# A change to a kernel

A Trainium2 kernel in raw Bass. Each change is traced through the code before it is run; then its result is given, and at the end why.

## The inputs

From the reference program:

~~~python
D_MODEL = 1024
BATCH = 1
SEQ = 128
DEPTH = 1
DEC_BATCH = 1
DEC_SEQ = 512
PAST_LEN = 128
GRID_W = 64
MIX_W = D_MODEL
LRU_W = MIX_W // 2
LRU_BLOCKS = 8
LRU_BS = LRU_W // LRU_BLOCKS
LRU_CONV = 4
LRU_PAD_L = 2
LRU_PAD_R = 1
RGLRU_C = 8.0
GLA_W = MIX_W - LRU_W
GLA_HEADS = 4
GLA_DV = GLA_W // GLA_HEADS
GLA_DK = GLA_DV // 2
GLA_QK = GLA_HEADS * GLA_DK
GLA_RANK = 16
GLA_TAU = 16.0
GLA_CHUNK = 64
N_GROUPS = 4
EXP_PER_GROUP = 4
N_EXPERTS = N_GROUPS * EXP_PER_GROUP
TOP_K_IN_GROUP = 2
D_EXPERT = 256
EPS = 1e-6
IN_SIZES = (LRU_W, LRU_W, GLA_QK, GLA_QK, GLA_W, GLA_W, 2 * GLA_RANK)
IN_SPLITS = tuple(int(s) for s in np.cumsum(IN_SIZES)[:-1])
IN_COLS = int(sum(IN_SIZES))
kernel_name = "hybrid_lru_gla_hmoe_diffusion_step"
~~~

The reference program's inputs, by name, type and shape:

~~~text
x_prompt: float32 [1, 128, 1024]
x_sample: float32 [1, 512, 1024]
state_lru: float32 [1, 1, 2, 512]
state_gla: float32 [1, 1, 2, 4, 64, 128]
c: float32 [1, 1024]
c_ctx: float32 [1024]
ada_w: float32 [1, 1024, 6144]
ada_b: float32 [1, 6144]
norm1_g: float32 [1, 1024]
w_in: float32 [1, 1024, 2592]
conv_w: float32 [1, 4, 512]
conv_b: float32 [1, 512]
lru_wr: float32 [1, 2, 8, 64, 64]
lru_br: float32 [1, 2, 512]
lru_wi: float32 [1, 2, 8, 64, 64]
lru_bi: float32 [1, 2, 512]
lru_lam: float32 [1, 2, 512]
gla_wg: float32 [1, 2, 16, 256]
gla_bg: float32 [1, 2, 256]
gla_norm_g: float32 [1, 128]
w_out: float32 [1, 1024, 1024]
norm2_g: float32 [1, 1024]
router_gw: float32 [1, 1024, 4]
router_gb: float32 [1, 4]
router_ew: float32 [1, 1024, 16]
router_eb: float32 [1, 16]
exp_w13: float32 [1, 16, 1024, 512]
exp_w2: float32 [1, 16, 256, 1024]
final_g: float32 [1024]
~~~

## The kernel

This version passes the check below. Parts that the changes do not touch are left out, as marked.

~~~python
from contextlib import ExitStack
import concourse.bass as bass
from concourse import mybir
F32 = mybir.dt.float32
I32 = mybir.dt.int32
U32 = mybir.dt.uint32
ALU = mybir.AluOpType
ACT = mybir.ActivationFunctionType
AX = mybir.AxisListType
P = 128
EPS = 1e-6
GRID_W = 64
CHUNK = 64
RGLRU_C = 8.0
GLA_TAU = 16.0
def hybrid_step(nc, x_prompt, x_sample, state_lru, state_gla, c, c_ctx, ada_w, ada_b, norm1_g, w_in,
# ... lines 17 to 19 left out
    D = x_sample.shape[2]
    NS = x_sample.shape[1]
    NP = x_prompt.shape[1]
    N = NS + NP
    KD = D // P
    NT = N // P
    ST = NS // P
    LW = lru_br.shape[2]
    LC = LW // P
    LB = lru_wr.shape[3]
    HEADS, DK, DV = state_gla.shape[3:]
# ... lines 31 to 34 left out
    SC = NS // CHUNK
    NG = router_gw.shape[2]
    NE = router_ew.shape[2]
# ... lines 38 to 45 stand in the diff
    assert (D, N, LC, QT, DV, NE, DC, NT) == (1024, 640, 4, 2, P, 16, 2, 5)
# ... lines 47 to 52 left out
    with ctx:
        def sb(name, shape, dt=F32):
            return ctx.enter_context(nc.sbuf_tensor(name, shape, dt))
        def sem(name):
            return ctx.enter_context(nc.semaphore(name))
        W_WORDS = KD * 512
# ... lines 59 to 65 left out
        TMPW = 12 * N + LC * XLP + LC * N + XLP + 16 * P
# ... lines 67 to 100 left out
        rows = [[tmp[:, 0:D], tmp[:, D:2 * D], tmp[:, 4 * N:4 * N + D], tmp[:, 4 * N + D:4 * N + 2 * D]],
# ... lines 102 to 106 left out
        e13 = [r1[:, 0:W_WORDS], wring[:, 1, :], wring[:, 2, :], tmp[:, o0:o0 + W_WORDS]]
        e13 = [w.rearrange("p (k f) -> p k f", k=KD) for w in e13]
        mix_flat = mixT[:, :, :].rearrange("p k n -> p (k n)")
        e2 = [vtok[:, 0:DC * D], wring[:, 0, 0:DC * D], wring[:, 0, DC * D:2 * DC * D], mix_flat[:, 0:DC * D]]
        e2 = [w.rearrange("p (k f) -> p k f", k=DC) for w in e2]
        junk = r1[:, :].rearrange("p (t d) -> p t d", t=NT)
        gx = mix_flat[:, DC * D:DC * D + 3 * D].rearrange("p (b d) -> p b d", b=3)
        xgT = tmp[:, 0:2 * D].rearrange("p (b k n) -> p b k n", b=2, k=KD)
        xr = xres[:, 0:3, :]
        ob = xres[:, 3:5, :]
# ... lines 117 to 123 stand in the diff
        NSM = 89
# ... lines 125 to 140 left out
        ones = sb("ones", [P, P])
        before = sb("before", [P, P])
# ... lines 143 to 149 left out
        dec = sb("dec", [P, 4, NC])
# ... lines 151 to 157 stand in the diff
            spaces[space][0] += a * b
            return tmp[:, lo:lo + a * b].rearrange("p (a b) -> p a b", a=a)
        sel_a = scratch_of(2 * NT, P, "mid").rearrange("p (i t) n -> p i t n", i=2)
# ... lines 161 to 165 left out
        at8 = scratch_of(2, 8).bitcast(U32)
        le8 = scratch_of(1, 8)[:, 0, :]
        r4 = scratch_of(5, NT * NG).rearrange("p a (t e) -> p a t e", t=NT)
# ... lines 169 to 178 stand in the diff
        ov_sel_a = tmp[:, 14 * N:14 * N + 2 * NT * P].rearrange("p (n q) -> p n q", n=2 * NT)
        ov_sel_b = tmp[:, 14 * N + 2 * NT * P:14 * N + 2 * NT * (P + 2 * NOV)].rearrange("p (n q) -> p n q", n=2 * NT)
        rt3 = scratch_of(4, 2 * NT)
        rt = sb("rt", [P, 8, NT])
# ... lines 183 to 199 stand in the diff
        ps = ctx.enter_context(nc.psum_tensor("ps", [P, 3, 1024], F32))
        ms = ctx.enter_context(nc.psum_tensor("ms", [P, 2, 512], F32))
# ... lines 202 to 323 left out
        back_out = [sem(f"back_out{i}") for i in range(3)]
        z_half = sem("z_half")
        z_sum = sem("z_sum")
        z_root = sem("z_root")
        normed = sem("normed")
        rows_done = [sem(f"rows_done{i}") for i in range(2)]
# ... lines 330 to 341 left out
        tables = sem("tables")
# ... lines 343 to 348 stand in the diff
        x_turned = sem("x_turned")
        first_turned = sem("first_turned")
        first_taken = sem("first_taken")
        x_taken = sem("x_taken")
        hid = sem("hid")
# ... lines 354 to 357 left out
        y_done = sem("y_done")
# ... lines 359 to 385 left out
        def wait_taken(eng, name):
            who, n = count(name)
            eng.wait_ge(took[who], n)
# ... lines 389 to 397 left out
        def _(sp):
# ... lines 399 to 472 left out
            for kind in range(4):
# ... lines 474 to 510 stand in the diff
                with sp.Fori(0, NOV) as i:
                    with sp.If(n_over > i):
                        e = sp.value_load(eidi[0:1, bass.ds(i, 1)], min_val=0, max_val=NE - 1)
                        sp.dma_start(e13[0], exp_w13[0, bass.ds(e, 1)].rearrange("a (k p) f -> p (a k) f", p=P)).then_inc(ov["w"], 16)
                        sp.dma_start(e2[0], exp_w2[0, bass.ds(e, 1)].rearrange("a (k p) f -> p (a k) f", p=P)).then_inc(ov["w"], 16)
# ... lines 516 to 520 left out
        def _(pool):
            n_chain = [0]
            def link(ins):
                n_chain[0] += 1
                ins.then_inc(pool_chain, 1)
                pool.wait_ge(pool_chain, n_chain[0])
# ... lines 527 to 529 left out
            nc.gpsimd.affine_select(out=ident[:, :], in_=ident[:, :], compare_op=ALU.not_equal, fill=1.0, base=0,
                                    pattern=[[-1, P]], channel_multiplier=1).then_inc(consts, 1)
# ... lines 532 to 540 left out
            nc.gpsimd.affine_select(out=before[:, :], in_=ones[:, :], compare_op=ALU.is_gt, fill=0.0, base=0,
                                    pattern=[[1, P]], channel_multiplier=-1)
            nc.gpsimd.affine_select(out=mask[:, 0, :], in_=ones[:, :], compare_op=ALU.is_ge, fill=0.0, base=0,
                                    pattern=[[1, P]], channel_multiplier=-1)
            link(nc.gpsimd.affine_select(out=mask[:, 1, :], in_=ones[:, :], compare_op=ALU.is_ge, fill=0.0, base=0,
                                         pattern=[[-1, P]], channel_multiplier=1))
# ... lines 547 to 553 stand in the diff
            link(nc.gpsimd.memset(gd[:, :], 1.0))
# ... lines 555 to 566 left out
            def rows_at(col):
# ... lines 568 to 603 stand in the diff
            gather(0)
            gather(1)
            gather(2)
# ... lines 607 to 626 stand in the diff
                all_landed()
# ... lines 628 to 648 left out
        def _(act):
            A = nc.scalar.activation
            n_chain = [0]
            def chain(ins):
                n_chain[0] += 1
                ins.then_inc(act_chain, 1)
# ... lines 655 to 879 left out
            def silu_of(u):
# ... lines 881 to 883 left out
                A(sact[:, u % 2, :], ms[:, u % 2, 0:DE], ACT.Silu).then_inc(silu, 1)
            act.wait_ge(x_turned, 1)
            A(xgT[:, 0, KD // 2:, :].rearrange("p k n -> p (k n)"), ps[:, 0, 512:D], ACT.Copy).then_inc(x_taken, 1)
            silu_of(0)
            def row_roots(u):
                for h in range(2):
                    act.wait_ge(z_half, 2 * u + h + 1)
# ... lines 891 to 904 stand in the diff
            with act.If(n_over > 0):
                with act.Fori(0, NOV) as i:
                    with act.If(n_over > i):
                        act.wait_ge(ov["hid"], i + 1)
                        A(sact[:, 0, :], ms[:, 0, 0:DE], ACT.Silu).then_inc(ov["silu"], 1)
# ... lines 910 to 917 left out
        def _(pe):
            mm = nc.tensor.matmul
# ... lines 920 to 1185 left out
            for t in range(NT):
                wait_taken(pe, f"oT{t}")
                start(f"mx{t}")
                mix(t, 0, range(0, 4))
# ... lines 1190 to 1195 stand in the diff
                if t == 0:
# ... lines 1197 to 1199 left out
                if t:
                    pe.wait_ge(router_ready, 1)
# ... lines 1202 to 1207 stand in the diff
                    turn_rows(t, 0)
# ... lines 1209 to 1212 left out
            table(NT - 2)
# ... lines 1214 to 1227 stand in the diff
                if u:
                    pe.wait_ge(x_taken, u)
                for k in range(KD):
                    i = nc.tensor.transpose(ps[:, 0, k * P:(k + 1) * P], gx[:, u % 3, k * P:(k + 1) * P], ident[:, :])
                    if u == 0 and k == KD // 2 - 1:
                        i.then_inc(first_turned, 1)
                i.then_inc(x_turned, 1)
            def hidden(u, ks):
                b = u % 2
                if u == 0:
# ... lines 1238 to 1250 stand in the diff
                b = u % 2
# ... lines 1252 to 1256 left out
                i.then_inc(a_turned, 1)
# ... lines 1258 to 1281 stand in the diff
            n_over = pe.value_load(eidi[0:1, NOV:NOV + 1], min_val=0, max_val=NOV)
# ... lines 1283 to 1312 left out
        def _(dve):
            V = nc.vector
            tt_, ts_, stt = V.tensor_tensor, V.tensor_scalar, V.scalar_tensor_tensor
            n_chain = [0]
            def chain(ins):
                n_chain[0] += 1
                ins.then_inc(dve_chain, 1)
            def settle():
                dve.wait_ge(dve_chain, n_chain[0])
            def link(ins):
                chain(ins)
                settle()
# ... lines 1325 to 1337 left out
                V.tensor_reduce(dst, src, AX.X, ALU.add).then_inc(took["D"], 1)
# ... lines 1339 to 1359 left out
                V.tensor_copy(hT[:, k, :], ready(f"xT{k}")[:, 0:N]).then_inc(took["D"], 1)
# ... lines 1361 to 1620 left out
            def by_group(ap):
                return ap.rearrange("p (g e) -> p g e", g=NG)
            def choose(t):
# ... lines 1624 to 1637 left out
                link(V.tensor_reduce(le8[:, 0:EG], oh_scr[:, 0, t, :].rearrange("p (g e) -> p e g", g=NG), AX.X, ALU.add))
# ... lines 1639 to 1656 stand in the diff
                link(tt_(oh_scr[:, :, t, :], r16[:, 0:2, t, :], rk, ALU.mult))
                mine = rank.rearrange("p (i t) -> p t i", i=2)[:, t, :]
                link(V.tensor_reduce(mine, oh_scr[:, :, t, :], AX.X, ALU.add))
                tt_(sel_a[:, :, t, :], numbers[:, :].rearrange("p (a n) -> p a n", a=1).to_broadcast([P, 2, P]),
                    mine.rearrange("p (i a) -> p i a", a=1).to_broadcast([P, 2, P]), ALU.is_equal).then_inc(placed, 1)
            def gather_table(t):
                dve.wait_ge(tables, t + 1)
                if t:
# ... lines 1665 to 1670 stand in the diff
                scaled_rows(t, 0)
                if t >= 2:
                    gather_table(t - 2)
                if t == 0:
                    dve.wait_ge(shift_sums, 1)
                    link(tt_(cb[:, :, :], ms[:, 1, 0:2 * (NG + NE)].rearrange("p (s n) -> p s n", s=2),
                             rbias[:, :].rearrange("p (a e) -> p a e", a=1).to_broadcast([P, 2, NG + NE]), ALU.add))
# ... lines 1678 to 1683 stand in the diff
            gather_table(NT - 2)
            choose(NT - 1)
# ... lines 1686 to 1699 stand in the diff
            link(ts_(rt[:, 2, :], rt[:, 0, :], 1.0, None, ALU.add))
            link(tt_(rt[:, 2, :], rt[:, 2, :], rt[:, 5, :], ALU.mult))
            link(V.reciprocal(rt[:, 6, :], rt[:, 2, :]))
# ... lines 1703 to 1709 stand in the diff
                step(ts_(scr, code, float(FIN), -float(FAR), ALU.is_ge, ALU.mult))
                step(stt(out_row[:, 0, units], code, float(FAR - FIN), scr, ALU.add, ALU.add))
# ... lines 1712 to 1745 stand in the diff
                    link(V.tensor_reduce(eidf[:, 0:NOV], eid_c[:, :, :], AX.X, ALU.add))
# ... lines 1747 to 1749 left out
            def take_x(u):
                dve.wait_ge(x_turned, u + 1)
                if u >= 2:
                    dve.wait_ge(hid, u - 1)
                V.tensor_copy(xgT[:, u % 2, :, :].rearrange("p k n -> p (k n)"), ps[:, 0, :]).then_inc(x_taken, 1)
            def activate(u):
                b = u % 2
# ... lines 1757 to 1763 stand in the diff
                dve.wait_ge(a_turned, u + 1)
# ... lines 1765 to 1776 stand in the diff
            def add_rows(u):
                for h in range(2):
                    cols = slice(512 * h, 512 * h + 512)
                    dve.wait_ge(y_done, 2 * u + h + 1)
                    tt_(g2[:, cols], ps[:, 2, cols], g2[:, cols], ALU.mult).then_inc(y_taken, 1)
                    dve.wait_ge(y_taken, 2 * u + h + 1)
                    if h == 0:
# ... lines 1784 to 1811 stand in the diff
                def each(col, n):
                    return col.rearrange("p (c a) -> p c a", a=1).to_broadcast([P, 2 * NT, n])
# ... lines 1814 to 1820 stand in the diff
                dve.wait_ge(ov["made"], 3)
                tt_(rt3[:, 3, :].rearrange("p (i t) -> p i t", i=2), rt3[:, 3, :].rearrange("p (i t) -> p i t", i=2),
                    tokid[:, :].rearrange("p (a t) -> p a t", a=1).to_broadcast([P, 2, NT]), ALU.add).then_inc(ov["made"], 1)
                dve.wait_ge(ov["made"], 4)
                tt_(ov_sel_b[:, :, 0:NOV], ov_sel_b[:, :, NOV:2 * NOV], each(rt3[:, 3, :], NOV), ALU.mult).then_inc(ov["made"], 1)
# ... lines 1826 to 1837 left out
                step(ts_(coded[:, 1, units], coded[:, 0, units], float(FIN), -float(FIN), ALU.is_ge, ALU.mult))
# ... lines 1839 to 1845 stand in the diff
                        V.tensor_copy(ov_num[:, 1:2], prompt[:, bass.ds(i + NE, 1)])
# ... lines 1847 to 1849 left out
                        V.tensor_copy(ov_idx[:, 0:1], slot_tok[:, bass.ds(i + NE, 1)]).then_inc(ov["tok"], 1)
                        dve.wait_ge(ov["tok"], i + 1)
                        stt(g2, rows[1][3], ov_num[:, 1:2], rows[0][3], ALU.mult, ALU.add).then_inc(ov["g2"], 1)
                        dve.wait_ge(ov["xT"], i + 1)
                        V.tensor_copy(xgT[:, 0, :, :].rearrange("p k n -> p (k n)"), ps[:, 0, :]).then_inc(ov["xg"], 1)
# ... lines 1855 to 1893 left out
~~~

## The check

Each version is built for the chip and then run in the instruction-level simulator with its race detector on. The run must end, and the outputs must be finite and agree with the reference within bounds. A version can fail by a data race, a semaphore race, a deadlock, NaN or inf, wrong values, a read of memory that it has not written, or a refusal by the build. The simulator fills memory that was never written with NaN and refuses most reads of bytes that still belong to an earlier tile. The race detector takes semaphore waits and drains, with what follows from them, as order. Queue order serves between TensorE's matmuls and transposes, except in the row-tile case below; on another engine it does not order a compute instruction's write after an earlier compute instruction's read, whatever the distance. It also counts as data races, when nothing orders them, two engines on one PSUM bank and 32-partition quadrant, reads included; two matmuls from different row tiles of one tiling mode into one bank and quadrant; and two Pool instructions in which different Q7 cores both read or both write the same 16 partitions, the cores being counted from each operand's start partition. A wait on an engine's compute instruction covers its earlier compute instructions. Most reads of SBUF or PSUM bytes last written under another tensor's name are refused, padding included.

## Change 1, to the kernel above

~~~diff
--- before.py
+++ after.py
@@ -38,8 +38,10 @@
     EG = NE // NG
     DE = exp_w2.shape[2]
     DC = DE // P
-    NOV = 2 * N // P - 1
+    CAP = P - 32
+    NOV = 2 * N // (CAP + 1)
     NU = NE + NOV
+    NW = EG
     PAD = GRID_W + 3
     PADS = NS // GRID_W * PAD
     XLP = PADS + NP + 3
@@ -117,7 +119,16 @@
         g2 = tmp[:, 10 * N:10 * N + D]
         sq = tmp[:, 10 * N + D:10 * N + 2 * D]
         fing = tmp[:, 4 * N:4 * N + D]
-        order_of = [EG * g + j for j in range(EG) for g in range(NG)]
+        shared_col = {0: 3, 2: 2 * NG, 3: 3 * NG + 1}
+        block_cols = [0, 1, 2, 4, 5, 6, 7, 9, 10, 11, 14, 15, 12]
+        load_cols = [0, 3, 1, 2, 4, 5, 6, 7, 9, 8, 10, 11, 14, 13, 15, 12]
+        load_slot = [0, 1, 2, 3, 0, 2, 1, 3, 0, 2, 1, 3, 0, 1, 2, 3]
+        freed_by = [None] * 4 + [0, 1, 2, 2, 3, 4, 5, 6, 7, 8, 9, 9]
+        NB = len(block_cols)
+        W1 = 3
+        def block_loads(u):
+            own, wave = block_cols[u], block_cols[u] // NG
+            return load_cols.index(own), load_cols.index(shared_col[wave]) if wave in shared_col else None
         sact = tmp[:, 10 * N + 2 * D:10 * N + 2 * D + 2 * DE].rearrange("p (b f) -> p b f", b=2)
         act_sb = vtok[:, DC * D:DC * D + 2 * DE].rearrange("p (b f) -> p b f", b=2)
         aT = gd[:, 0:2 * DE].rearrange("p (b k n) -> p b k n", b=2, k=DC)
@@ -151,7 +162,7 @@
         st = sb("st", [P, 4, NT])
         rw = sb("rw", [P, KD, NG + NE])
         rbias = sb("rbias", [P, NG + NE])
-        spaces = {"mid": [4 * N + 2 * D, 10 * N], "end": [14 * N + 5 * D, TMPW]}
+        spaces = {"mid": [4 * N + 2 * D, 10 * N], "end": [14 * N + 5 * D, TMPW], "low": [2 * D + 64, 4 * N]}
         def scratch_of(a, b, space="end"):
             lo, hi = spaces[space]
             assert lo + a * b <= hi
@@ -169,10 +180,11 @@
         r16 = scratch_of(3, NT * NE).rearrange("p a (t e) -> p a t e", t=NT)
         csum = scratch_of(NT, NE)
         tok_sel = scratch_of(2, NT * NE)
-        th_scr = csum.rearrange("p a b -> p (a b)")[:, 0:NE * (NT - 1)].rearrange("p (a b) -> p a b", a=NE)
-        eid_c = tok_sel.rearrange("p a b -> p (a b)")[:, 0:NOV * NE].rearrange("p (a b) -> p a b", a=NOV)
+        th_scr = csum.rearrange("p a b -> p (a b)")[:, 0:NE * NT].rearrange("p (a b) -> p a b", a=NE)
         tok_sel = tok_sel.rearrange("p a (t e) -> p a t e", t=NT)
-        gate_sel = scratch_of(2, NT * 2 * NE).rearrange("p a (t h e) -> p a t h e", t=NT, h=2)
+        gate_sel = scratch_of(2, NT * 2 * NE)
+        eid_c = gate_sel.rearrange("p a b -> p (a b)")[:, 0:NOV * NE].rearrange("p (a b) -> p a b", a=NOV)
+        gate_sel = gate_sel.rearrange("p a (t h e) -> p a t h e", t=NT, h=2)
         oh_scr = scratch_of(2, NT * NE).rearrange("p a (t e) -> p a t e", t=NT)
         rt2 = scratch_of(6, 2 * NT)
         tok_sum = scratch_of(1, NE)[:, 0, :]
@@ -183,17 +195,29 @@
         xb = rt[:, :, :].rearrange("p a t -> p (a t)")[:, 0:2 * LC].rearrange("p (c s) -> p c s", c=LC)
         numbers = sb("numbers", [P, P])
         tokid = sb("tokid", [P, NT])
-        thresholds = sb("thresholds", [P, NT - 1])
+        thresholds = sb("thresholds", [P, NT])
         cnt = sb("cnt", [P, 6, NE])
         eidf = sb("eidf", [P, NOV + 1])
         eidi = sb("eidi", [P, NOV + 1], I32)
         slot_tok = sb("slot_tok", [P, NU], I32)
-        slot_gate = sb("slot_gate", [P, NU])
+        ordi = sb("ordi", [P, NE], I32)
         FIN, FAR = 1024, 4096
-        coded = scratch_of(2, NU)
-        prompt = scratch_of(1, NU)[:, 0, :]
+        coded = scratch_of(2, NU, "low")
+        prompt = scratch_of(1, NU, "low")[:, 0, :]
+        gate_last = scratch_of(2, NU, "low")
+        slot_gate, slot_last = gate_last[:, 0, :], gate_last[:, 1, :]
         back_row = sb("back_row", [P, NU], I32)
-        out_row = scratch_of(2, NU).bitcast(I32)
+        out_row = scratch_of(2, NU, "low").bitcast(I32)
+        load_key = scratch_of(1, NE, "low")[:, 0, :]
+        key_end = scratch_of(1, NG, "low")[:, 0, :]
+        in_wave = scratch_of(NW, NE, "low")
+        wave_of = scratch_of(1, NE, "low")[:, 0, :]
+        cap_of = scratch_of(1, NE, "low")[:, 0, :]
+        ordf = scratch_of(1, NE, "low")[:, 0, :]
+        tok_table = scratch_of(1, NE, "low")[:, 0, :]
+        tok_rows = scratch_of(1, NE, "low")[:, 0, :]
+        wave_scr = scratch_of(NW, NE, "low")
+        gate_scr = scratch_of(2, NW * NE).rearrange("p h (w e) -> p h w e", w=NW)
         un = scratch_of(5, NE, "mid")
         ov_idx = sb("ov_idx", [P, 4], I32)
         ov_num = sb("ov_num", [P, 2])
@@ -343,6 +367,9 @@
         gates_placed = sem("gates_placed")
         gate_table = sem("gate_table")
         routed = sem("routed")
+        summed = sem("summed")
+        counted = sem("counted")
+        ordered = sem("ordered")
         e13_in = [sem(f"e13_in{i}") for i in range(4)]
         e2_in = [sem(f"e2_in{i}") for i in range(4)]
         gx_in = [sem(f"gx_in{i}") for i in range(3)]
@@ -474,37 +501,50 @@
                 load_row(1, kind)
             sp.wait_ge(lfin_t_out, 1)
             sp.dma_start(state_lru_new[0, 0].rearrange("s (c n) -> (s c) n", n=P), lfin_t[:, :]).then_inc(outs, 16)
-            def load13(u):
-                w = exp_w13[0, order_of[u]].rearrange("(k p) f -> p k f", p=P)
-                sp.dma_start(e13[u % 4], w).then_inc(e13_in[u % 4], 16)
-            def load2(u):
-                w = exp_w2[0, order_of[u]].rearrange("(k p) f -> p k f", p=P)
-                sp.dma_start(e2[u % 4], w).then_inc(e2_in[u % 4], 16)
-            load13(0)
-            load2(0)
-            load13(1)
+            def expert_of(n):
+                c = load_cols[n]
+                return sp.value_load(ordi[0:1, c:c + 1], min_val=0, max_val=NE - 1)
+            def load13(n, e):
+                w = exp_w13[0, bass.ds(e, 1)].rearrange("a (k p) f -> p (a k) f", p=P)
+                sp.dma_start(e13[load_slot[n]], w).then_inc(e13_in[load_slot[n]], 16)
+            def load2(n, e):
+                w = exp_w2[0, bass.ds(e, 1)].rearrange("a (k p) f -> p (a k) f", p=P)
+                sp.dma_start(e2[load_slot[n]], w).then_inc(e2_in[load_slot[n]], 16)
             for t in range(NT):
+                if t == 1:
+                    sp.wait_ge(ordered, 1)
+                    first = [expert_of(n) for n in range(4)]
+                    load13(0, first[0])
+                    load2(0, first[0])
+                    load13(1, first[1])
+                if t == NT - 1:
+                    wait_taken(sp, "mx4")
+                    load13(2, first[2])
                 sp.wait_ge(h2_ready, t + 1)
                 sp.dma_start(h2_d[t * P:(t + 1) * P, :], h2[:, t % 2, :]).then_inc(h2_out[t % 2], 16)
                 sp.wait_ge(x1_half, 2 * t + 2)
                 sp.dma_start(xacc_d[t * P:(t + 1) * P, :], xres[:, t, :]).then_inc(x1_out, 16)
-            wait_taken(sp, "mx4")
+            load2(1, first[1])
             sp.wait_ge(gx_in[0], 16)
-            load2(1)
-            load13(2)
-            load2(2)
+            load2(2, first[2])
             sp.wait_ge(logits_ready, NT)
             for i in range(2):
                 sp.wait_ge(h2_out[i], 16 * ((NT - i + 1) // 2))
-            load13(3)
-            load2(3)
+            load13(3, first[3])
+            load2(3, first[3])
             sp.wait_ge(h2_ready, NT)
             sp.dma_start(fing, final_g.rearrange("(a n) -> a n", a=1).to_broadcast([P, D])).then_inc(fg_in, 16)
-            for u in range(4, NE):
-                sp.wait_ge(hid, u - 3)
-                load13(u)
-                sp.wait_ge(y_done, 2 * (u - 3))
-                load2(u)
+            sp.wait_ge(ordered, 2)
+            before_it = None
+            for n in range(4, NE + 1):
+                if n < NE:
+                    e = expert_of(n)
+                    sp.wait_ge(hid, freed_by[n] + 1)
+                    load13(n, e)
+                if n > 4:
+                    sp.wait_ge(y_done, 2 * (freed_by[n - 1] + 1))
+                    load2(n - 1, before_it)
+                before_it = e
             sp.wait_ge(moe_done, 1)
             n_over = sp.value_load(eidi[0:1, NOV:NOV + 1], min_val=0, max_val=NOV)
             with sp.If(n_over > 0):
@@ -547,7 +587,7 @@
             link(nc.gpsimd.memset(mask[0:CHUNK, 0, CHUNK:P], 0.0))
             link(nc.gpsimd.memset(mask[CHUNK:P, 1, 0:CHUNK], 0.0))
             nc.gpsimd.iota(numbers[:, :], pattern=[[1, P]], base=0, channel_multiplier=0, allow_small_or_imprecise_dtypes=True)
-            nc.gpsimd.iota(thresholds[:, :], pattern=[[P, NT - 1]], base=P, channel_multiplier=0, allow_small_or_imprecise_dtypes=True)
+            nc.gpsimd.iota(thresholds[:, :], pattern=[[P, NT]], base=0, channel_multiplier=0, allow_small_or_imprecise_dtypes=True)
             nc.gpsimd.iota(tokid[:, :], pattern=[[P, NT]], base=-N, channel_multiplier=1, allow_small_or_imprecise_dtypes=True) \
                 .then_inc(consts, 1)
             wait_taken(pool, "g3")
@@ -568,36 +608,38 @@
                 return bass.IndirectOffsetOnAxis(ap=col.bitcast(U32), axis=0)
             def gather(u):
                 b = u % 3
-                e = order_of[u]
+                e = block_cols[u]
                 if u >= 3:
                     pool.wait_ge(x_turned, u - 2)
                 pool.indirect_dma_start(gx[:, b, :], None, h2_d[:, :], rows_at(slot_tok[:, e:e + 1]),
                                         bounds_check=N - 1, oob_is_err=False).then_inc(gx_in[b], 16)
             def gather_residual(u):
-                e = order_of[u]
+                e = block_cols[u]
                 if u >= 3:
                     pool.wait_ge(back_out[u % 3], 16 * (u // 3))
-                if u >= 3 + NG:
-                    pool.wait_ge(normed, u - 3 - NG + 1)
+                if u in (10, 11):
+                    pool.wait_ge(back_out[(u - 2) % 3], 16 * ((u - 2) // 3 + 1))
+                if u >= 3 + W1:
+                    pool.wait_ge(normed, u - 3 - W1 + 1)
                 pool.indirect_dma_start(xr[:, u % 3, :], None, xacc_d[:, :], rows_at(slot_tok[:, e:e + 1]),
                                         bounds_check=N - 1, oob_is_err=False).then_inc(xr_in[u % 3], 16)
             def put_back(u):
-                e = order_of[u]
+                e = block_cols[u]
                 pool.wait_ge(z_half, 2 * u + 2)
                 pool.indirect_dma_start(xacc_d[:, :], rows_at(back_row[:, e:e + 1]), xr[:, u % 3, :], None,
                                         bounds_check=N - 1, oob_is_err=False).then_inc(back_out[u % 3], 16)
             def give_out(u):
-                e = order_of[u]
-                pool.wait_ge(normed, u - NG + 1)
+                e = block_cols[u]
+                pool.wait_ge(normed, u - W1 + 1)
                 pool.indirect_dma_start(y_sample[0], rows_at(out_row[:, 0, e:e + 1]), ob[:, u % 2, :], None,
                                         bounds_check=NS - 1, oob_is_err=False).then_inc(rows_done[u % 2], 16)
                 pool.indirect_dma_start(y_prompt[0], rows_at(out_row[:, 1, e:e + 1]), ob[:, u % 2, :], None,
                                         bounds_check=NP - 1, oob_is_err=False).then_inc(rows_done[u % 2], 16)
             def all_landed():
                 for i in range(3):
-                    pool.wait_ge(back_out[i], 16 * ((NE - i + 2) // 3))
+                    pool.wait_ge(back_out[i], 16 * ((NB - i + 2) // 3))
                 for i in range(2):
-                    pool.wait_ge(rows_done[i], 32 * (NE - NG) // 2)
+                    pool.wait_ge(rows_done[i], 32 * (NB - W1) // 2)
             pool.wait_ge(routed, 1)
             for i in range(2):
                 pool.wait_ge(h2_out[i], 16 * ((NT - i + 1) // 2))
@@ -607,20 +649,21 @@
             pool.wait_ge(x1_out, 16 * NT)
             gather_residual(0)
             gather_residual(1)
+            pool.wait_ge(routed, 2)
             gather(3)
-            for u in range(NE):
-                if u + 4 < NE:
+            for u in range(NB):
+                if u + 4 < NB:
                     gather(u + 4)
-                if u > NG:
+                if u > W1:
                     give_out(u - 1)
                 if u == 0:
                     pool.wait_ge(decoded, 1)
-                if u + 1 < NE:
+                if u + 1 < NB:
                     put_back(u)
-                if u + 2 < NE:
+                if u + 2 < NB:
                     gather_residual(u + 2)
-            give_out(NE - 1)
-            put_back(NE - 1)
+            give_out(NB - 1)
+            put_back(NB - 1)
             pool.wait_ge(moe_done, 1)
             n_over = pool.value_load(eidi[0:1, NOV:NOV + 1], min_val=0, max_val=NOV)
             with pool.If(n_over > 0):
@@ -891,14 +934,14 @@
                     cols = slice(512 * h, 512 * h + 512)
                     A(sq[:, cols], xr[:, u % 3, cols], ACT.Square, accum_out=un[:, h, u:u + 1]).then_inc(z_sum, 1)
                     if h == 0:
-                        act.wait_ge(z_sum, 3 * (u - NG) + 1)
+                        act.wait_ge(z_sum, 3 * (u - W1) + 1)
                         A(un[:, 2, u:u + 1], un[:, 0, u:u + 1], ACT.Identity, bias=eps[:, 0:1], scale=1 / D).then_inc(z_sum, 1)
-                act.wait_ge(z_sum, 3 * (u - NG) + 3)
+                act.wait_ge(z_sum, 3 * (u - W1) + 3)
                 A(un[:, 3, u:u + 1], un[:, 1, u:u + 1], ACT.Sqrt, bias=un[:, 2, u:u + 1], scale=1 / D).then_inc(z_root, 1)
-            for u in range(NE):
-                if u + 1 < NE:
+            for u in range(NB):
+                if u + 1 < NB:
                     silu_of(u + 1)
-                if u >= NG:
+                if u >= W1:
                     row_roots(u)
             n_over = act.value_load(eidi[0:1, NOV:NOV + 1], min_val=0, max_val=NOV)
             act.sem_inc(moe_done, 1)
@@ -1190,6 +1233,8 @@
                 if t:
                     turn_rows(t - 1, 0)
                     turn_rows(t - 1, 1)
+                if t == 2:
+                    pe.wait_ge(ordered, 1)
                 if t >= 2:
                     table(t - 2)
                 mix(t, 0, range(4, KD)).then_inc(mx_half, 1)
@@ -1202,6 +1247,9 @@
                     router(t - 1, 0)
                     router(t - 1, 1)
                 mix(t, 1, range(0, 6))
+                if t == 1:
+                    pe.wait_ge(summed, 1)
+                    mm(ms[:, 1, 384:384 + NE], ones[:, :], csum[:, 0, :], start=True, stop=True, skip_group_check=True)
                 if t:
                     rank(t - 1)
                 if t == NT - 1:
@@ -1214,14 +1262,16 @@
             turn_rows(NT - 1, 1)
             router(NT - 1, 1)
             rank(NT - 1)
+            pe.wait_ge(summed, 2)
+            mm(ps[:, 1, 512:512 + NE], ones[:, :], csum[:, NT - 1, :], start=True, stop=True, skip_group_check=True).then_inc(counted, 1)
             table(NT - 1)
-            pe.wait_ge(gates_placed, 1)
-            mm(ms[:, 0, 256:256 + NE], ones[:, :], csum[:, NT - 1, :], start=True, stop=True, skip_group_check=True)
-            for n in range(2 * NT):
-                i = mm(ms[:, 0, 288:288 + 2 * NE], sel_a[:, n // NT, n % NT, :],
-                       gate_sel[:, n // NT, n % NT, :, :].rearrange("p h e -> p (h e)"), start=(n == 0),
-                       stop=(n == 2 * NT - 1), skip_group_check=True)
-            i.then_inc(gate_table, 1)
+            def gates_by_place():
+                pe.wait_ge(gates_placed, 1)
+                for n in range(2 * NT):
+                    i = mm(ps[:, 1, 544:544 + 2 * NE], sel_a[:, n // NT, n % NT, :],
+                           gate_sel[:, n // NT, n % NT, :, :].rearrange("p h e -> p (h e)"), start=(n == 0),
+                           stop=(n == 2 * NT - 1), skip_group_check=True)
+                i.then_inc(gate_table, 1)
             def turn_x(u):
                 b = u % 2
                 pe.wait_ge(gx_in[u % 3], 16 * (u // 3 + 1))
@@ -1238,13 +1288,22 @@
                     pe.wait_ge(first_taken, 1)
                 else:
                     pe.wait_ge(x_taken, u + 1)
-                pe.wait_ge(e13_in[u % 4], 16 * (u // 4 + 1))
+                own, shared = block_loads(u)
+                pe.wait_ge(e13_in[load_slot[own]], 16 * (own // 4 + 1))
+                if shared is not None:
+                    pe.wait_ge(e13_in[load_slot[shared]], 16 * (shared // 4 + 1))
                 if u >= 2:
                     pe.wait_ge(act_ready, u - 1)
                 for k in ks:
                     if u == 0 and k == KD // 2:
                         pe.wait_ge(x_taken, 1)
-                    i = mm(ms[:, b, :], xgT[:, b, k, :], e13[u % 4][:, k, :], start=(k == 0), stop=(k == KD - 1))
+                    if shared is None:
+                        i = mm(ms[:, b, :], xgT[:, b, k, :], e13[load_slot[own]][:, k, :], start=(k == 0), stop=(k == KD - 1))
+                        continue
+                    for r in range(0, P, 32):
+                        w = e13[load_slot[own if r < CAP else shared]]
+                        i = mm(ms[r:r + 32, b, :], xgT[:, b, k, r:r + 32], w[:, k, :], start=(k == 0), stop=(k == KD - 1),
+                               skip_group_check=True)
                 if k == KD - 1:
                     i.then_inc(hid, 1)
             def turn_a(u):
@@ -1258,24 +1317,34 @@
             def output(u):
                 b = u % 2
                 pe.wait_ge(a_taken, u + 1)
-                pe.wait_ge(e2_in[u % 4], 16 * (u // 4 + 1))
+                own, shared = block_loads(u)
+                pe.wait_ge(e2_in[load_slot[own]], 16 * (own // 4 + 1))
+                if shared is not None:
+                    pe.wait_ge(e2_in[load_slot[shared]], 16 * (shared // 4 + 1))
                 for half in range(2):
                     if u:
                         pe.wait_ge(y_taken, 2 * u - 1 + half)
+                    cols = slice(half * 512, (half + 1) * 512)
                     for k in range(DC):
-                        i = mm(ps[:, 2, half * 512:(half + 1) * 512], aT[:, b, k, :], e2[u % 4][:, k, half * 512:(half + 1) * 512],
-                               start=(k == 0), stop=(k == DC - 1))
+                        if shared is None:
+                            i = mm(ps[:, 2, cols], aT[:, b, k, :], e2[load_slot[own]][:, k, cols], start=(k == 0), stop=(k == DC - 1))
+                            continue
+                        for r in range(0, P, 32):
+                            w = e2[load_slot[own if r < CAP else shared]]
+                            i = mm(ps[r:r + 32, 2, cols], aT[:, b, k, r:r + 32], w[:, k, cols], start=(k == 0), stop=(k == DC - 1),
+                                   skip_group_check=True)
                     i.then_inc(y_done, 1)
             turn_x(0)
             hidden(0, range(KD))
             turn_x(1)
-            for u in range(NE):
-                if u + 1 < NE:
+            gates_by_place()
+            for u in range(NB):
+                if u + 1 < NB:
                     hidden(u + 1, range(0, KD // 2))
                 turn_a(u)
-                if u + 2 < NE:
+                if u + 2 < NB:
                     turn_x(u + 2)
-                if u + 1 < NE:
+                if u + 1 < NB:
                     hidden(u + 1, range(KD // 2, KD))
                 output(u)
             pe.wait_ge(moe_done, 1)
@@ -1639,18 +1708,22 @@
                 largest(1, le8[:, :])
                 link(tt_(r4[:, 3:5, t, :], numbers[:, 0:EG].rearrange("p (a e) -> p a e", a=1).to_broadcast([P, 2, EG]),
                          at8[:, 1, 0:2].rearrange("p (i a) -> p i a", a=1).to_broadcast([P, 2, EG]), ALU.is_equal))
-                chain(ts_(rt3[:, 0, :].rearrange("p (i t) -> p t i", i=2)[:, t, :], at8[:, 1, 0:2], 0.5 / EG, None, ALU.mult))
+                chain(ts_(rt3[:, 0, :].rearrange("p (i t) -> p t i", i=2)[:, t, :], at8[:, 1, 0:2], 1.0, None, ALU.mult))
                 pair = r4[:, 3:5, t, :].rearrange("p i (a e) -> p i a e", a=1).to_broadcast([P, 2, NG, EG])
                 link(tt_(r16[:, 0:2, t, :].rearrange("p i (g e) -> p i g e", g=NG), pair,
                          r4[:, 2, t, :].rearrange("p (i g a) -> p i g a", i=1, a=1).to_broadcast([P, 2, NG, EG]), ALU.mult))
                 tt_(r16[:, 2, t, :], r16[:, 0, t, :], r16[:, 1, t, :], ALU.add).then_inc(choice, 1)
                 chain(ts_(tok_sel[:, :, t, :], r16[:, 0:2, t, :], tokid[:, t:t + 1], None, ALU.mult))
                 dve.wait_ge(choice, t + 1)
-                if t:
+                if t == 1:
+                    dve.wait_ge(summed, 1)
+                if t == 0:
+                    V.tensor_copy(csum[:, 0, :], r16[:, 2, 0, :]).then_inc(summed, 1)
+                elif t == NT - 1:
+                    tt_(csum[:, t, :], csum[:, t - 1, :], r16[:, 2, t, :], ALU.add).then_inc(summed, 1)
+                else:
                     chain(tt_(csum[:, t, :], csum[:, t - 1, :], r16[:, 2, t, :], ALU.add))
-                else:
-                    chain(V.tensor_copy(csum[:, 0, :], r16[:, 2, 0, :]))
-            rank, number, base, beyond, pos, unit = (rt2[:, n, :] for n in range(6))
+            rank, over, base, beyond, pos, unit = (rt2[:, n, :] for n in range(6))
             def put(t):
                 dve.wait_ge(ranks, t + 1)
                 rk = ms[:, 1, 128 + t * NE:128 + (t + 1) * NE].rearrange("p (a e) -> p a e", a=1).to_broadcast([P, 2, NE])
@@ -1665,6 +1738,56 @@
                     link(tt_(tok_sum, ms[:, 1, 256:256 + NE], tok_sum, ALU.add))
                 else:
                     link(V.tensor_copy(tok_sum, ms[:, 1, 256:256 + NE]))
+            place_in_group = numbers[:, 0:EG].rearrange("p (a e) -> p a e", a=1).to_broadcast([P, NG, EG])
+            def group_end(op):
+                link(V.tensor_reduce(key_end, by_group(wave_scr[:, 0, :]), AX.X, op))
+                return key_end.rearrange("p (g a) -> p g a", a=1).to_broadcast([P, NG, EG])
+            def name_experts(waves):
+                link(tt_(wave_scr[:, waves, :], in_wave[:, waves, :],
+                         numbers[:, 0:NE].rearrange("p (a e) -> p a e", a=1).to_broadcast([P, waves.stop - waves.start, NE]), ALU.mult))
+                cols = slice(NG * waves.start, NG * waves.stop)
+                link(V.tensor_reduce(ordf[:, cols], wave_scr[:, waves, :].rearrange("p w (g e) -> p (w g) e", e=EG), AX.X, ALU.add))
+                V.tensor_copy(ordi[:, cols], ordf[:, cols]).then_inc(ordered, 1)
+            def first_wave():
+                link(stt(by_group(wave_scr[:, 0, :]), by_group(ms[:, 1, 384:384 + NE]), float(EG), place_in_group, ALU.mult, ALU.add))
+                least = group_end(ALU.min)
+                link(tt_(by_group(in_wave[:, 0, :]), by_group(wave_scr[:, 0, :]), least, ALU.is_equal))
+                name_experts(slice(0, 1))
+            def later_waves():
+                dve.wait_ge(counted, 1)
+                link(V.tensor_copy(cnt[:, 0, :], ps[:, 1, 512:512 + NE]))
+                link(stt(by_group(load_key), by_group(cnt[:, 0, :]), float(EG), place_in_group, ALU.mult, ALU.add))
+                link(stt(load_key, load_key, 1.0, in_wave[:, 0, :], ALU.add, ALU.subtract))
+                link(ts_(in_wave[:, 2, :], in_wave[:, 0, :], -1.0, 1.0, ALU.mult, ALU.add))
+                link(tt_(wave_scr[:, 0, :], load_key, in_wave[:, 2, :], ALU.mult))
+                most = group_end(ALU.max)
+                link(tt_(by_group(in_wave[:, 1, :]), by_group(wave_scr[:, 0, :]), most, ALU.is_equal))
+                link(stt(wave_scr[:, 0, :], in_wave[:, 0, :], float(FAR), load_key, ALU.mult, ALU.add))
+                least = group_end(ALU.min)
+                link(tt_(by_group(in_wave[:, 3, :]), by_group(wave_scr[:, 0, :]), least, ALU.is_equal))
+                link(tt_(in_wave[:, 2, :], in_wave[:, 2, :], in_wave[:, 1, :], ALU.subtract))
+                link(tt_(in_wave[:, 2, :], in_wave[:, 2, :], in_wave[:, 3, :], ALU.subtract))
+                name_experts(slice(1, NW))
+                link(stt(wave_of, in_wave[:, 2, :], 2.0, in_wave[:, 1, :], ALU.mult, ALU.add))
+                link(stt(wave_of, in_wave[:, 3, :], 3.0, wave_of, ALU.mult, ALU.add))
+                link(ts_(cap_of, in_wave[:, 1, :], float(P - CAP), float(CAP), ALU.mult, ALU.add))
+            def fill_shared(wave, dst_rows, src_rows):
+                src = shared_col[wave]
+                for b, c in enumerate(block_cols[u] for u in range(NB) if block_cols[u] // NG == wave):
+                    i = V.tensor_copy(dst_rows(slice(CAP, P), c), src_rows(slice(32 * b, 32 * b + 32), src))
+                    if b < 2:
+                        chain(i)
+                return i
+            def tok_place(rows, c):
+                return slot_tok[rows, c:c + 1]
+            def tok_row(rows, c):
+                return tok_rows[rows, c:c + 1]
+            def gate_place(rows, c):
+                return gate_last[rows, :, c:c + 1]
+            def by_wave(dst, table, waves, scr):
+                n = waves.stop - waves.start
+                link(tt_(scr, table.rearrange("p (a e) -> p a e", a=1).to_broadcast([P, n, NE]), in_wave[:, waves, :], ALU.mult))
+                link(V.tensor_reduce(dst, scr.rearrange("p w (g e) -> p (w g) e", e=EG), AX.X, ALU.add))
             dve.wait_ge(consts, 3)
             for t in range(NT):
                 residual(t, 0)
@@ -1678,6 +1801,8 @@
                 if t:
                     choose(t - 1)
                     put(t - 1)
+                if t == 1:
+                    first_wave()
                 residual(t, 1)
                 scaled_rows(t, 1)
                 normed_rows(t)
@@ -1686,14 +1811,35 @@
             put(NT - 1)
             tt_(r4[:, 0, :, :], lg[:, :, NE:NE + NG], top8[:, 0, :, 0:1].to_broadcast([P, NT, NG]), ALU.subtract).then_inc(gready, 1)
             tt_(rt[:, 7, :], top8[:, 1, :, 1], top8[:, 1, :, 0], ALU.subtract).then_inc(eready, 1)
-            link(stt(rt3[:, 1, :], rank, float(P), rt3[:, 0, :], ALU.is_ge, ALU.add))
+            dve.wait_ge(tables, NT)
+            link(stt(tok_table, ms[:, 1, 256:256 + NE], float(N), tok_sum, ALU.add, ALU.add))
+            by_wave(tok_rows[:, 0:NG], tok_table, slice(0, 1), wave_scr[:, 0:1, :])
+            chain(V.tensor_copy(slot_tok[0:CAP, 0:NG], tok_rows[0:CAP, 0:NG]))
+            fill_shared(0, tok_place, tok_row).then_inc(routed, 1)
+            later_waves()
+            dve.wait_ge(first_turned, 1)
+            V.tensor_copy(xgT[:, 0, 0:KD // 2, :].rearrange("p k n -> p (k n)"), ps[:, 0, 0:512]).then_inc(first_taken, 1)
+            by_wave(tok_rows[:, NG:NE], tok_table, slice(1, NW), wave_scr[:, 1:NW, :])
+            link(V.tensor_copy(slot_tok[:, NG:NE], tok_rows[:, NG:NE]))
+            chain(fill_shared(2, tok_place, tok_row))
+            fill_shared(3, tok_place, tok_row).then_inc(routed, 1)
+            oh = r16[:, 0:2, :, :]
+            def pick(dst, what):
+                link(tt_(oh_scr[:, :, :, :], oh, what, ALU.mult))
+                link(V.tensor_reduce(dst.rearrange("p (i t) -> p i t", i=2), oh_scr[:, :, :, :], AX.X, ALU.add))
+            def across(row):
+                return row.rearrange("p (a b e) -> p a b e", a=1, b=1).to_broadcast([P, 2, NT, NE])
+            pick(unit, across(wave_of))
+            pick(over, across(cap_of))
+            link(tt_(over, rank, over, ALU.subtract))
+            link(stt(rt3[:, 1, :], rt3[:, 0, :], float(NW), unit, ALU.add, ALU.subtract))
+            link(stt(rt3[:, 1, :], over, 0.0, rt3[:, 1, :], ALU.is_ge, ALU.mult))
+            link(tt_(rt3[:, 1, :], rt3[:, 1, :], unit, ALU.add))
             when = rt3[:, 1, :].rearrange("p (i t) -> p i t", i=2)
             last = rt3[:, 2, :].rearrange("p (i t) -> p i t", i=2)
             link(tt_(last, when, when[:, ::-1, :], ALU.is_gt))
             link(tt_(gate_sel[:, :, :, 1, :], r16[:, 0:2, :, :],
                      last.rearrange("p i (t a) -> p i t a", a=1).to_broadcast([P, 2, NT, NE]), ALU.mult))
-            dve.wait_ge(tables, NT)
-            stt(slot_tok[:, 0:NE], ms[:, 1, 256:256 + NE], float(N), tok_sum, ALU.add, ALU.add).then_inc(routed, 1)
             dve.wait_ge(gexp, 1)
             dve.wait_ge(eexp, 1)
             link(V.tensor_reduce(rt[:, 5, :], r4[:, 1, :, :], AX.X, ALU.add))
@@ -1703,7 +1849,6 @@
             link(tt_(rt[:, 7, :], rt[:, 6, :], rt[:, 0, :], ALU.mult))
             gates_of = rt[:, 6:8, :].rearrange("p i (t a) -> p i t a", a=1).to_broadcast([P, 2, NT, NE])
             tt_(gate_sel[:, :, :, 0, :], r16[:, 0:2, :, :], gates_of, ALU.mult).then_inc(gates_placed, 1)
-            oh = r16[:, 0:2, :, :]
             def decode(units, step):
                 code, scr = coded[:, 0, units], coded[:, 1, units]
                 step(V.tensor_copy(back_row[:, units], code))
@@ -1712,34 +1857,31 @@
                 step(ts_(scr, code, float(FIN + NS), -float(FAR), ALU.is_ge, ALU.mult))
                 step(stt(out_row[:, 1, units], code, float(FAR - FIN - NS), scr, ALU.add, ALU.add))
                 step(ts_(prompt[:, units], slot_tok[:, units], float(NS), None, ALU.is_ge))
-            def pick(dst, what):
-                link(tt_(oh_scr[:, :, :, :], oh, what, ALU.mult))
-                link(V.tensor_reduce(dst.rearrange("p (i t) -> p i t", i=2), oh_scr[:, :, :, :], AX.X, ALU.add))
-            def across(row):
-                return row.rearrange("p (a b e) -> p a b e", a=1, b=1).to_broadcast([P, 2, NT, NE])
             def full_units(dst, src, op, n, scr):
-                m = NT - 1
+                m = NT
                 link(tt_(scr, src.rearrange("p (n a) -> p n a", a=1).to_broadcast([P, n, m]),
                          thresholds[:, :].rearrange("p (a m) -> p a m", a=1).to_broadcast([P, n, m]), op))
                 link(V.tensor_reduce(dst, scr, AX.X, ALU.add))
             dve.wait_ge(gate_table, 1)
-            link(V.tensor_copy(cnt[:, 0, :], ms[:, 0, 256:256 + NE]))
-            chain(V.tensor_copy(slot_gate[:, 0:NE], ms[:, 0, 288:288 + NE]))
-            link(stt(coded[:, 0, 0:NE], ms[:, 0, 288 + NE:288 + 2 * NE], float(FIN), slot_tok[:, 0:NE], ALU.mult, ALU.add))
+            for n in range(2):
+                by_wave(gate_last[:, n, 0:NE], ps[:, 1, 544 + n * NE:544 + (n + 1) * NE], slice(0, NW), gate_scr[:, n, :, :])
+            for wave in shared_col:
+                link(fill_shared(wave, gate_place, gate_place))
+            link(stt(coded[:, 0, 0:NE], slot_last[:, 0:NE], float(FIN), slot_tok[:, 0:NE], ALU.mult, ALU.add))
             def count_units(part):
                 if part == 0:
-                    pick(number, across(numbers[:, 0:NE]))
-                    full_units(cnt[:, 1, :], cnt[:, 0, :], ALU.is_gt, NE, th_scr[:, 0:NE, :])
+                    link(tt_(cnt[:, 5, :], cnt[:, 0, :], cap_of, ALU.subtract))
+                    full_units(cnt[:, 1, :], cnt[:, 5, :], ALU.is_gt, NE, th_scr[:, 0:NE, :])
                     link(V.tensor_tensor_scan(cnt[:, 2, :], ones[:, 0:NE], cnt[:, 1, :], 0.0, ALU.mult, ALU.add))
-                    link(stt(cnt[:, 3, :], cnt[:, 2, :], float(NE - 1), cnt[:, 1, :], ALU.add, ALU.subtract))
+                    link(tt_(cnt[:, 3, :], cnt[:, 2, :], cnt[:, 1, :], ALU.subtract))
                 elif part == 1:
                     pick(base, across(cnt[:, 3, :]))
-                    full_units(beyond, rank, ALU.is_ge, 2 * NT, th_scr[:, 0:2 * NT, :])
-                    link(stt(pos, beyond, -float(P), rank, ALU.mult, ALU.add))
+                    full_units(beyond, over, ALU.is_ge, 2 * NT, th_scr[:, 0:2 * NT, :])
+                    link(stt(pos, beyond, -float(P), over, ALU.mult, ALU.add))
+                    link(ts_(pos, pos, float(P), None, ALU.add))
                     link(tt_(base, base, beyond, ALU.add))
-                    link(tt_(base, base, number, ALU.subtract))
-                    link(stt(base, beyond, 1.0, base, ALU.min, ALU.mult))
-                    link(tt_(unit, number, base, ALU.add))
+                    link(stt(unit, beyond, 1.0, base, ALU.min, ALU.mult))
+                    link(ts_(unit, unit, -1.0, None, ALU.add))
                 elif part == 2:
                     link(tt_(eid_c[:, :, :], cnt[:, 2, :].rearrange("p (a e) -> p a e", a=1).to_broadcast([P, NOV, NE]),
                              numbers[:, 0:NOV].rearrange("p (n a) -> p n a", a=1).to_broadcast([P, NOV, NE]), ALU.is_le))
@@ -1757,7 +1899,7 @@
                 dve.wait_ge(silu, u + 1)
                 if u >= 2:
                     dve.wait_ge(a_turned, u - 1)
-                e = order_of[u]
+                e = block_cols[u]
                 stt(act_sb[:, b, :], sact[:, b, :], slot_gate[:, e:e + 1], ms[:, b, DE:2 * DE], ALU.mult, ALU.mult).then_inc(act_ready, 1)
             def take_a(u):
                 b = u % 2
@@ -1765,12 +1907,10 @@
                 if u >= 2:
                     dve.wait_ge(y_done, 2 * (u - 1))
                 V.tensor_copy(aT[:, b, :, :].rearrange("p k n -> p (k n)"), ps[:, 1, 0:DE]).then_inc(a_taken, 1)
-            dve.wait_ge(first_turned, 1)
-            V.tensor_copy(xgT[:, 0, 0:KD // 2, :].rearrange("p k n -> p (k n)"), ps[:, 0, 0:512]).then_inc(first_taken, 1)
             take_x(1)
             link(tt_(rows[1][3], rows[1][3], rows[0][3], ALU.subtract))
             def row_gates(u):
-                e = order_of[u]
+                e = block_cols[u]
                 if u:
                     dve.wait_ge(z_half, 2 * u)
                 link(stt(g2, rows[1][3], prompt[:, e:e + 1], rows[0][3], ALU.mult, ALU.add))
@@ -1784,28 +1924,28 @@
                         dve.wait_ge(xr_in[u % 3], 16 * (u // 3 + 1))
                     tt_(xr[:, u % 3, cols], xr[:, u % 3, cols], g2[:, cols], ALU.add).then_inc(z_half, 1)
             def norm_rows(u):
-                dve.wait_ge(z_root, u - NG + 1)
+                dve.wait_ge(z_root, u - W1 + 1)
                 link(V.reciprocal(un[:, 4, u:u + 1], un[:, 3, u:u + 1]))
-                if u == NG:
+                if u == W1:
                     dve.wait_ge(fg_in, 16)
-                if u >= NG + 2:
-                    dve.wait_ge(rows_done[u % 2], 32 * ((u - NG) // 2))
+                if u >= W1 + 2:
+                    dve.wait_ge(rows_done[u % 2], 32 * ((u - W1) // 2))
                 stt(ob[:, u % 2, :], xr[:, u % 3, :], un[:, 4, u:u + 1], fing, ALU.mult, ALU.mult).then_inc(normed, 1)
             activate(0)
             decode(slice(0, NE), link)
             dve.sem_inc(decoded, 1)
-            for u in range(NE):
+            for u in range(NB):
                 take_a(u)
                 row_gates(u)
-                if u + 2 < NE:
+                if u + 2 < NB:
                     take_x(u + 2)
-                if u > NG:
+                if u > W1:
                     norm_rows(u - 1)
-                if u + 1 < NE:
+                if u + 1 < NB:
                     activate(u + 1)
                 add_rows(u)
                 count_units(u)
-            norm_rows(NE - 1)
+            norm_rows(NB - 1)
             dve.wait_ge(moe_done, 1)
             n_over = dve.value_load(eidi[0:1, NOV:NOV + 1], min_val=0, max_val=NOV)
             with dve.If(n_over > 0):
@@ -1814,7 +1954,7 @@
                 def rows_of(row, n):
                     return row.rearrange("p (a n) -> p a n", a=1).to_broadcast([P, 2 * NT, n])
                 tt_(ov_sel_a[:, :, :], rows_of(numbers[:, :], P), each(pos, P), ALU.is_equal).then_inc(ov["made"], 1)
-                tt_(ov_sel_b[:, :, NOV:2 * NOV], rows_of(numbers[:, NE:NU], NOV), each(unit, NOV), ALU.is_equal) \
+                tt_(ov_sel_b[:, :, NOV:2 * NOV], rows_of(numbers[:, 0:NOV], NOV), each(unit, NOV), ALU.is_equal) \
                     .then_inc(ov["made"], 1)
                 dve.wait_ge(ov["made"], 2)
                 ts_(rt3[:, 3, :], rt3[:, 2, :], float(FIN), None, ALU.mult).then_inc(ov["made"], 1)
@@ -1839,7 +1979,7 @@
                 step(tt_(slot_tok[:, units], coded[:, 0, units], coded[:, 1, units], ALU.add))
                 decode(units, step)
                 for i in range(2):
-                    dve.wait_ge(rows_done[i], 32 * (NE - NG) // 2)
+                    dve.wait_ge(rows_done[i], 32 * (NB - W1) // 2)
                 with dve.Fori(0, NOV) as i:
                     with dve.If(n_over > i):
                         V.tensor_copy(ov_num[:, 0:1], slot_gate[:, bass.ds(i + NE, 1)])
~~~

### Trace

**1. Hunks, in order.**
- Constants: CAP=96, NOV=1280//97=13, NU=29, NW=4.
- `order_of` is replaced by `block_cols` (NB=13), `load_cols`, `load_slot`, `freed_by`, W1=3.
- New space "low", tmp[2112:2560]; `th_scr` becomes 16×5; `eid_c` moves onto `gate_sel`; new `ordi`, `gate_last`, wave scratch, `gate_scr`.
- New semaphores `summed`, `counted`, `ordered`.
- SP: expert loads indexed from `ordi`, moved into the t loop.
- Pool: thresholds from 0; gather and scatter loops over NB; wait `routed` 2.
- ACT: NB, W1.
- PE: count matmuls into ms[:,1,384:400] and ps[:,1,512:528]; gates into ps[:,1,544:576]; 32-column matmuls.
- DVE: `summed`, wave functions, `fill_shared`, new `slot_tok` writes, moved `first_taken` copy, overflow arithmetic.

**2. Space.** "low" holds 448 words: 58+29+58+58 = 203, plus 16+4+64+5·16+64 = 228, total 431. It fits. `eid_c` needs 208 of 320 words and `th_scr` 80 of 80. Other users of tmp[2112:2560] during the t loop would be in lines left out.

**3. ms bank 1 at t=1.** The count matmul waits `summed` 1, which follows the linked `cb` read of that bank. `first_wave` follows `put(0)`, whose `ranks` wait is on `rank(0)`, issued after the count matmul. The Trainium skill, "PSUM — Partial Sum Buffer", states that matmuls complete in program order. `table(0)` is held off the bank by `pe.wait_ge(ordered, 1)`. The body of `router` is left out.

**4. ps[:,1,512:] (bank 3).** It is written after `summed` 2 and read after `counted`. `gates_by_place` waits `gates_placed`, raised after `later_waves`. DVE reads the gates after `gate_table`. `turn_a` output is read at ps[:,1,0:256], bank 2. No two engines meet on bank 3 in the printed lines.

**5. csum.** `dve.wait_ge(summed, 1)` orders csum[0] before its use at t=1. `th_scr` overwrites csum only after the `counted` wait. `eid_c` overwrites `gate_sel` after `gate_table`.

**6. Weight slots.** Each group of four loads uses each slot once, so `16*(own//4+1)` counts correctly. Previous holder against `freed_by`:
- n=4: block 0; n=5, slot 2: block 1; n=6, slot 1 (shared column 3): block 2; n=7: block 2.
- n=8..11: blocks 3, 4, 5, 6; n=12: block 7; n=13, slot 1 (column 10): block 8.
- n=14, slot 2 (shared column 8): block 9; n=15: block 9.

All entries agree. For cycles: `hidden(10)` needs load 13, which waits `hid` 9 and sits behind `y_done` of block 6, both earlier on PE. `output(10)` needs `load2(13)`, behind `hid` 10, also earlier. At n=16, `before_it` holds expert 15.

**7. Start-up cycle?** `routed` 1 releases gather(0), then `first_turned`, the DVE copy, `first_taken` and `hidden(0)`. `gates_placed` follows on DVE and needs only `gexp` and `eexp`, whose ACT lines are left out. `take_x(1)` follows `gate_table`, and `turn_x(1)` precedes `gates_by_place`. The printed waits form no cycle.

**8. xacc_d ordering.** Groups per block: b0{0,3}, b1{1,3}, b2{2,3}, b3{0}, b4{1}, b5{2}, b6{3}, b7{1,0}, b8{2,0}, b9{3,0}, b10{2,1}, b11{3,1}, b12{0}. Blocks at u−3 and earlier are covered by the `back_out` waits. Closer pairs of different waves sharing a group are b8/b10 and b9/b11.
- u=10 waits back_out[2] ≥ 48, meaning blocks 2, 5, 8.
- u=11 waits back_out[0] ≥ 64, meaning blocks 0, 3, 6, 9.

Both are met by `put_back` calls already issued. `all_landed` wants 5, 4, 4 scatters and 160 per `rows_done`; blocks 3..12 split five and five. `norm_rows(5)` waits rows_done[1] ≥ 32 (block 3), and `norm_rows(6)` rows_done[0] ≥ 32 (block 4).

**9. 32-column matmuls.** K=128, M=32, output at partitions 0/32/64/96: column tiles in one row tile. The Trainium skill, "TensorE: Matmul & The Clock Gate", allows those four positions, while also noting a hardware bug for quadrant 3 in its xbus table. Each `start` clears only its own quadrant, so the four groups do not disturb each other. A refusal at partition 96 is not established by the printed lines.

**10. Wave and overflow values.** The keys 4·count+place are distinct within a group, so waves 1, 3 and 2 each name one expert. `when` is the wave, or 4+place on overflow. A non-overflowing wave-0 row is never last, which justifies W1=3. An excess of at most 544 gives five thresholds. `pos = over − 128·beyond + 128`, and `unit = base + beyond − 1`, or −1 without overflow, matching `numbers[:, 0:NOV]`.

**11. Who writes slot_tok?** The removed line wrote `slot_tok[:, 0:NE]` on all 128 partitions. The new writers are:
- `slot_tok[0:CAP, 0:NG]`: partitions 0..95, columns 0..3.
- `fill_shared(0, ...)`: partitions 96..127 for c in `block_cols` with c//4 == 0, that is 0, 1, 2.
- `slot_tok[:, NG:NE]`: columns 4..15, all partitions, then the fills of waves 2 and 3.

Is slot_tok[96:128, 3] written? Column 3 is `shared_col[0]`, a source only, and is absent from `block_cols`. Partitions 96..127 of column 3 have no writer.

**12. Who reads it?** `stt(coded[:, 0, 0:NE], slot_last[:, 0:NE], float(FIN), slot_tok[:, 0:NE], ...)` reads all 128 partitions of columns 0..15. `decode` reads them again in `ts_(prompt[:, units], slot_tok[:, units], ...)`. Both run unconditionally. `slot_tok` is its own `sb` tensor, and no printed line clears it. No block consumes column 3 afterwards, so the outputs would not show it; the fault is the read itself of 32 unwritten words.

**13. Remaining DVE neighbours.** The unchained `fill_shared(...).then_inc(routed, 1)` and `ordi` copies are covered by the next `link`, and later writes to `ordf` and `tok_rows` go to other columns. `gate_last[:, n, 0:NE]` is written on all partitions before its fills. `by_wave` on the gates has one PSUM input only.

**14. Weighing.** The semaphore counts, slot reuse and DRAM ordering close on printed lines. The read of slot_tok[96:128, 3] happens on every schedule, just after `gate_table`, and the check lists a read of unwritten memory as a failure. A build refusal at partition 96 would come earlier but is only possible. A pass needs the fill pattern to go through as a harmless int32 value. The forecast is a read of memory never written.

Verdict before the run: it reads memory that it has not written, or goes out of bounds (chance of passing: 27 in 100).

### Result

The version read memory that it had not written, or went out of bounds.

~~~text
RuntimeError: Attempt to read data for sbuf tensor slot_tok (id: 46) accessed memory that's partially uninitialized
~~~

## Trying a fix

Step 11 of the trace already found this fault. The message's partially uninitialized `slot_tok` is partitions 96..127 of column 3, absent from `block_cols`. The read of columns 0..15 into `coded` meets it. A full-height wave-0 copy supplies those words; `link` must then order the overlapping fills.

~~~diff
--- before.py
+++ after.py
@@ -1815,5 +1815,5 @@
             link(stt(tok_table, ms[:, 1, 256:256 + NE], float(N), tok_sum, ALU.add, ALU.add))
             by_wave(tok_rows[:, 0:NG], tok_table, slice(0, 1), wave_scr[:, 0:1, :])
-            chain(V.tensor_copy(slot_tok[0:CAP, 0:NG], tok_rows[0:CAP, 0:NG]))
+            link(V.tensor_copy(slot_tok[:, 0:NG], tok_rows[:, 0:NG]))
             fill_shared(0, tok_place, tok_row).then_inc(routed, 1)
             later_waves()
~~~

Every word of `slot_tok[:, 0:NE]` is now written before `coded` and `prompt` read it, and columns 0, 1 and 2 still end with their fills. The copy and the fills now write the same bytes, and the wait inside `link` orders them; no semaphore total needs changing. The remaining risk is a second fault in code that the first run had not reached, such as the 32-column matmuls, block gathers or overflow arithmetic. Chance of passing: 70 in 100.

The patched version passed the check.

The run confirms that the wider copy ends the refusal; it was not run on a chip. No block uses the added words, so the patch only quiets the check, and it gives up the disjoint writes: the fills wait. A copy of the missing range alone would avoid that overlap. The forecast's "had not reached, such as the 32-column matmuls, block gathers" is partly false: `gather(0)` and the matmuls of `hidden(0)` precede `gate_table`, hence the read.

## Why change 1 failed

The deciding rule is the check's: a VectorE read of unwritten SBUF bytes fails, whether or not the result is used. The message does not name the instruction; the `stt` into `coded` is the first printed read that spans the gap. Before the change, one `stt` wrote all 128 partitions of `slot_tok[:, 0:NE]`. By the printed code only the checker objects: stale words pass elementwise into columns that no block reads. A chip run: not run.

The trace in hindsight. Steps 11 and 12 decided it, and they hold. One entry of step 8 is false: it lists b12{0}, but block 12 is column 12 of wave 3, so `block_loads` and `fill_shared(3, ...)` give its partitions 96..127 to the shared column 13, and its groups are {0,1}. This adds no unordered pair, since blocks 10 and 11 are of the same wave and block 9 is at u−3. Steps 2, 3 and 7 rested on left-out lines (other users of tmp[2112:2560], the body of `router`, the ACT lines for `gexp` and `eexp`), and said so. The first result settles the doubt of step 9: the build accepted the matmuls at partition 96. It also shows that the unwritten int32 words do not pass as harmless, the opening left in step 14. The patched version differs only in the wave-0 copy and its wait, and it passed, so the orderings of steps 3 to 8 held in the simulator.

To carry over. When one full-tile write is replaced by piecewise writes over partition and column ranges, list the union of the pieces against every later whole-range read, including columns kept only as a source and never consumed.
